# A change to a kernel

A Trainium2 kernel in Tile. Each change is traced through the code before it is run; then its result is given, and at the end why.

## The inputs

From the reference program:

~~~python
D_MODEL = 1024
BATCH = 1
SEQ = 256
DEPTH = 2
HEAD_DIM = 64
EPS = 1e-6
SWA_Q_HEADS = 8
SWA_KV_HEADS = 2
SWA_GROUP = SWA_Q_HEADS // SWA_KV_HEADS
WINDOW = 128
BLOCK = 128
SWA_WIDTH = SWA_Q_HEADS * HEAD_DIM
KV_WIDTH = SWA_KV_HEADS * HEAD_DIM
SSM_WIDTH = D_MODEL // 2
SSM_GROUP_CH = 16
SSM_GROUPS = SSM_WIDTH // SSM_GROUP_CH
SSM_STATE = 64
DT_MIN = 0.001
DT_MAX = 0.1
EVEN_IN = SWA_WIDTH + 2 * KV_WIDTH + SSM_WIDTH
EVEN_MIX = SWA_WIDTH + SSM_WIDTH
SB_HEADS = D_MODEL // HEAD_DIM
SB_WIDTH = SB_HEADS * HEAD_DIM
SB_BLOCK = 128
D_FF = -(-8 * D_MODEL // (3 * 256)) * 256
N_EVEN = (DEPTH + 1) // 2
N_ODD = DEPTH // 2
DEPTH_2 = 1
GLA_HEADS = 4
GLA_DK = 64
GLA_DV = 128
GLA_LOWRANK = 16
GLA_TAU = 16.0
GLA_CHUNK = 64
MOBA_HEADS = 8
MOBA_DH = 64
MOBA_BLOCK = 256
MOBA_TOPK = 3
MOBA_QCHUNK = 128
REL_BUCKETS = 32
REL_MAX_DIST = 128
MEM_LEN = 256
MEM_HEADS = 4
MEM_DH = 128
N_GROUPS = 4
EXPERTS_PER_GROUP = 8
N_EXPERTS = N_GROUPS * EXPERTS_PER_GROUP
def setup_inputs(seed=0):
    out = dict(first_inputs(seed))
    for name, value in second_inputs(seed + 1).items():
        if name != "x":
            out[name + "_2"] = value
    return out
def setup_inputs(seed=0):
    import zlib
    import numpy as np
    out = dict(_drawn_inputs(seed))
    spreads = {}
    factors = {'even_norm': 3.682,
     'q_norm': 5.761,
     'k_norm': 8.0,
     'sinks': 4.31,
     'ssm_a_re': 56.502,
     'ssm_c_im': 2.692,
     'ssm_b_glu': 8.0,
     'odd_norm': 2.729,
     'g_mem_2': 8.0,
     'g_mix_2': 3.109,
     'b_alpha_2': 3.601,
     'g_gla_head_2': 3.69,
     'g_cross_2': 8.0,
     'b_router_group_2': 28.896,
     'b_router_expert_2': 57.288,
     'g_final_2': 8.057,
     'g_moe_2': 8.0,
     'w_router_group_2': 2.77,
     'w_router_expert_2': 2.835}
    for name, (base, spread) in spreads.items():
        noise = np.random.default_rng([zlib.crc32(name.encode()), seed]).standard_normal(out[name].shape)
        drawn = base * np.exp(spread * noise) if base else spread * noise
        out[name] = __import__('jax').numpy.asarray(drawn.astype(out[name].dtype))
    for name, factor in factors.items():
        out[name] = (out[name] * factor).astype(out[name].dtype)
    return out
~~~

## The kernel

This version passes the check below. Parts that the changes do not touch are left out, as marked.

~~~python
import math
from contextlib import ExitStack
import numpy as np
import concourse.bass as bass
import concourse.tile as tile
from concourse import mybir
F32 = mybir.dt.float32
F32R = mybir.dt.float32r
BF16 = mybir.dt.bfloat16
I32 = mybir.dt.int32
AF = mybir.ActivationFunctionType
OP = mybir.AluOpType
AX = mybir.AxisListType
PSUM = bass.MemoryType.PSUM
P = 128
# ... lines 16 to 37 left out
class K:
    def __init__(self, tc, a, out, stop=None):
        self.tc, self.nc, self.a, self.out, self.stop = tc, tc.nc, a, out, stop
        self.ctx = ExitStack()
        self.tg = 0
    def pool(self, name, bufs=1, ctx=None, **kw):
        if kw.get("space") != bass.MemoryType.DRAM:
            kw["reuse_waits"] = "tile"
        return (ctx or self.ctx).enter_context(self.tc.tile_pool(name=name, bufs=bufs, **kw))
    def b8_of(self, pool):
        return lambda: pool.tile([P, 2048], F32, tag="b8", name="b8")
    def b8(self, name, dt=F32):
        self.nt += 1
        t = self.trot[self.nt % len(self.trot)]()
        return t if dt == F32 else t.bitcast(dt)
    def ps(self, name="ps"):
        return self.psum.tile([P, 512], F32, tag="ps", name=name)
    def accs(self, ctx):
        pool = self.pool("acc", 1, ctx, space=PSUM)
        return [[pool.tile([P, 512], F32, name=f"acc{t}{c}") for c in range(2)] for t in range(2)]
    def pa(self, name):
        return self.psa.tile([P, 512], F32, tag="pa", name=name)
    def mm(self, out, lhsT, rhs, start, stop, **kw):
        self.lastmm = self.nc.tensor.matmul(out, lhsT, rhs, start=start, stop=stop, **kw).ins
# ... lines 62 to 69 left out
    def load(self, src):
        n1, n2 = src.shape[1], src.shape[2]
        w = self.wtile(n1, n2)
        with self.after(*self.queue):
            ins = self.nc.sync.dma_start(w, src).ins
        if self.queue:
            self.queue = [ins]
        return w
    def wtile(self, n1, n2):
        self.nw += 1
        return self.wrot[self.nw % len(self.wrot)]().rearrange("p (a b) -> p a b", a=n1)
    def grow(self, name, nw, nh, nt, ctx=None):
        ctx = ctx or self.ctx
        keep = self.wrot, self.hrot, self.trot
        def back():
            self.wrot, self.hrot, self.trot = keep
        ctx.callback(back)
        if nw:
            wpool = self.pool(name + "w", nw, ctx)
            self.wrot, self.nw = [lambda: wpool.tile([P, 2048], F32, tag="w", name="w")] * nw + self.wrot, -1
# ... lines 90 to 92 left out
        if nt:
            self.trot, self.nt = [self.b8_of(self.pool(name + "t", nt, ctx))] * nt + self.trot, -1
    def base(self):
        ctx = ExitStack()
        keep = self.wrot, self.hrot, self.nw, self.nh
        def back():
            self.wrot, self.hrot, self.nw, self.nh = keep
        ctx.callback(back)
        self.wrot, self.hrot, self.nw, self.nh = self.wbase, self.hbase, -1, -1
# ... lines 102 to 105 left out
    def after(self, *ins):
        st = ExitStack()
        for i in ins:
            st.enter_context(self.tc.issue_after(i))
        return st
    def split(self, w):
# ... lines 112 to 115 left out
        with self.after(*self.hold):
            self.last = self.put_split(h, l, w, self.low)
        return h, l
    def load_cols(self, w, c0):
        return self.load(w[:, c0:c0 + 256].rearrange("(k p) n -> p k n", p=P))
    def wcols(self, w, c0):
        t = self.load(w[:, c0:c0 + 256].rearrange("(k p) n -> p k n", p=P))
        return [self.split(t[:, :, f * P:(f + 1) * P]) for f in range(2)]
    def wcolk(self, w, c0):
        t = self.load(w[:, c0:c0 + 256].rearrange("(k p) n -> p k n", p=P))
        return [self.split(t[:, 4 * c:4 * c + 4]) for c in range(2)]
    def wrows(self, w, r0):
        t = self.load(w[r0:r0 + 256, :].rearrange("(k p) n -> p k n", p=P))
        return [self.split(t[:, f:f + 1]) for f in range(2)]
    def wquad(self, w, c0):
        t = self.load(w[:, c0:c0 + 512].rearrange("(k p) n -> p k n", p=P))
# ... lines 132 to 135 left out
    def rsqrt(self, y, v, scale, pool, v2=None):
        V = self.nc.vector
# ... lines 138 to 141 left out
        if v2 is not None:
# ... lines 143 to 146 left out
        V.tensor_scalar(yi, x.bitcast(I32), 1, None, op0=OP.arith_shift_right)
# ... lines 148 to 166 left out
            self.nc.scalar.activation(junk, xt[:, c * 512:(c + 1) * 512], AF.Square, scale=1.0 / 32,
                                      accum_out=ss[:, c:c + 1])
        r = self.small.tile([P, 1], F32, tag="rstd", name="rstd")
        self.rsqrt(r, ss[:, 0:1], None, self.small, ss[:, 1:2])
        return r
# ... lines 172 to 178 stand in the diff
        for k in ks or range(nk):
            if not isinstance(wp, tuple):
                self.mm(out, wp[:, k, fs], xp[:, k], first and k == 0, k == nk - 1)
                continue
            self.mm3(out, (wp[0][:, k, fs], wp[1][:, k, fs]), (xp[0][:, k], xp[1][:, k]),
                     first and k == 0, k == nk - 1, skip_group_check=ks is not None)
    def gemm_ts(self, ps, halves, xp, cs=(0, 1)):
        for c in cs:
            wp = halves[c]
            for t in range(2):
                tk = slice(t * P, (t + 1) * P)
# ... lines 190 to 197 left out
    def ffn(self, x, i):
        nc, a = self.nc, self.a
        V = nc.vector
        wg, wu, wd = a["ffn_w_gate"][i], a["ffn_w_up"][i], a["ffn_w_down"][i]
        n = DFF // 256
        def gate_up(j):
            ld = [self.load_cols(w, j * 256) for w in (wg, wu)]
            return [[self.split(t[:, :, f * P:(f + 1) * P]) for t in ld] for f in range(2)]
        with self.base():
            w0 = gate_up(0)
        nrm = self.norm = Norm(self, x, a["ffn_norm"][i], "fx")
        xp = nrm.xp
        yield
# ... lines 211 to 216 stand in the diff
                return hq[j], self.wrows(wd, j * 256)
            for j in range(n):
                wp = gate_up(j) if j else w0
                ps = [self.ps("gu") for _ in range(2)]
                for ks in ((range(4), range(4, 8)) if j == 0 else (range(8),)):
                    for f in range(2):
                        for c in range(2):
                            self.gemm_ws(ps[f][:, c * S:(c + 1) * S], wp[f][c], xp, ks=ks, first=c == 0)
                            if j + f + c + ks[0] == 0:
# ... lines 226 to 238 left out
                if 0 < j < n - 1:
                    piece = down(j - 1)
                    for t in range(2):
                        self.accumulate(acc, [piece], t, j == 1, False)
            self.nh = -1
            late = [down(n - 2), down(n - 1)]
            self.finish(x, acc, late, False)
# ... lines 246 to 253 stand in the diff
        for c in cs:
            cols = slice(c * 512, (c + 1) * 512)
            for i, (l, w) in enumerate(k):
                if not isinstance(w, tuple):
                    self.mm(acc[t][c], l[:, ts], w[:, 0, cols], first and i == 0, last and i == len(k) - 1)
                    continue
                (lh, ll), (wh, wl) = l, w
                self.mm3(acc[t][c], (lh[:, ts], ll[:, ts]), (wh[:, 0, cols], wl[:, 0, cols]),
                         first and i == 0, last and i == len(k) - 1)
    def out_proj(self, x, pieces, mp, skew=1, hooks=(), acc=None):
        ctx = ExitStack()
        acc = acc or self.accs(ctx)
        n = len(mp) // 2
        late = []
        for j in range(n):
# ... lines 269 to 271 left out
            if j < n - 1 - skew:
                for t in range(2):
                    self.accumulate(acc, [piece], t, j == 0, False)
            else:
                late.append(piece)
        self.finish(x, acc, late, len(late) == n)
        ctx.close()
    def finish(self, x, acc, late, first):
        self.norm = None
        self.pre_next()
        def done(t, c):
            self.residual(x, acc, t, c)
# ... lines 284 to 287 left out
        for i, piece in enumerate(late):
            self.accumulate(acc, [piece], 0, first and i == 0, i == len(late) - 1)
        self.accumulate(acc, late, 1, first, True, (0,))
# ... lines 291 to 293 left out
        self.accumulate(acc, late, 1, first, True, (1,))
        done(1, 1)
    def even(self, x):
        nc, a = self.nc, self.a
        V = nc.vector
        ctx = ExitStack()
# ... lines 300 to 308 left out
        keep = self.wrot
        h = self.hrot[0]
        s5.bd = [h().bitcast(F32).rearrange("p (s b q) -> p s b q", s=16, b=4) for c in range(2)]
        self.wrot, self.nw = [lambda: h().bitcast(F32)] * 2 + self.wbase, -1
# ... lines 313 to 319 left out
        for f in range(2):
            cs = slice(f * P, (f + 1) * P)
            nc.sync.dma_start(tu[0][:, :, cs], w[:, 768:1024][:, cs].rearrange("(k p) n -> p k n", p=P))
        with self.after(self.made):
# ... lines 324 to 334 left out
        xT = self.xtile("l", "ex").rearrange("p (k n) -> p k n", k=8)
        for j in range(4):
# ... lines 337 to 341 left out
            ks = slice(2 * j, 2 * j + 2)
            if j % 2 == 0:
                turned = V.tensor_tensor(xT[:, ks], pv, gc[:, ks, None].to_broadcast([P, 2, S]), op=OP.mult).ins
            else:
                for i in range(2):
                    nc.scalar.activation(xT[:, 2 * j + i], pv[:, i], AF.Copy, scale=gc[:, 2 * j + i:2 * j + i + 1])
        with self.after(turned):
# ... lines 349 to 352 left out
        for j in range(2):
            for f in range(2):
                self.gemm_ws(pu[j][:, f * S:(f + 1) * S], tu[j], xT, f=f)
            if j == 0:
                with self.after(self.lastmm):
# ... lines 358 to 368 left out
        for j in range(3):
            pq = self.pa("qkv")
            wt = self.load_cols(w, j * 256)
            for t in range(2):
                if 2 * j + t == 3:
                    s5.states_in(0)
                    first = self.lastmm
                for k in range(8):
                    with self.after(*([first] if 2 * j + t >= 3 else [])):
                        self.mm(pq[:, t * 256:(t + 1) * 256], xT[:, k, t * P:(t + 1) * P], wt[:, k], k == 0, k == 7)
# ... lines 379 to 400 left out
        self.wrot, self.nw = self.wbase, -1
        wos = [heads_rows(0)]
        wglu = self.load(a["ssm_w_glu"][0].rearrange("(k p) n -> p k n", p=P))
# ... lines 404 to 407 left out
        with self.after(s5.last):
# ... lines 409 to 445 left out
        self.wrot = keep
        hkeep = self.hrot
        self.hrot, self.nh = [lambda: hp.tile([P, 2048], F32R, tag="wh", name="wh")] * 3 + [lambda: keep[0]().bitcast(F32R)], -1
        self.hold = [s5.last]
        late = [[self.split(wt[:, f:f + 1]) for f in range(2)] for wt in wos[2:]]
        self.hrot, self.hold = hkeep, [nxt]
        self.xgbuf = lambda: self.r8("xg")
# ... lines 453 to 458 stand in the diff
        nc = self.nc
        ss = pool.tile([P, 2, 10], F32, tag="qss", name="qss")
        junk = self.junkp.tile([P, 512], BF16, tag="junk", name="junk").bitcast(F32)
        for sq, hs in ((qT, slice(0, 8)), (junk, slice(8, 10))):
            sq = sq.rearrange("p k n -> p (k n)") if hs.start == 0 else sq
# ... lines 464 to 474 left out
        for t in range(2):
            ts = slice(t * P, (t + 1) * P)
# ... lines 477 to 484 left out
            for c in range(2):
                pr = slice(64 * c, 64 * c + 64)
                nc.scalar.activation(kT[pr, :, c, ts], pk[pr, 0:256].rearrange("p (k n) -> p k n", k=2), AF.Copy)
    def swa(self, pool, t, qT, kT, v, sink8, rq, mix):
        nc = self.nc
        ts = slice(t * P, (t + 1) * P)
# ... lines 491 to 506 left out
    def soft_exp(self, pool, s, nh, nk, score, bias, scale, sink8, rq=None):
# ... lines 508 to 513 left out
        for h0 in range(0, nh, per):
# ... lines 515 to 517 left out
            if bias is None:
# ... lines 519 to 527 left out
        if rq is not None:
# ... lines 529 to 532 left out
        if sink8 is not None:
# ... lines 534 to 539 left out
        if sink8 is not None:
# ... lines 541 to 546 left out
    def transpose_p(self, pool, dst, s, den, nh, nk):
# ... lines 548 to 550 left out
        for c in range(0, nh, 4):
            hs = slice(c, c + 4)
# ... lines 553 to 561 left out
    def odd(self, x):
        nc, a = self.nc, self.a
        V = nc.vector
# ... lines 565 to 570 left out
        ctx = ExitStack()
# ... lines 572 to 584 left out
        for c in (0, 2, 4, 5):
            cs = slice(c * P, (c + 1) * P)
            nc.gpsimd.affine_select(out=self.sbmask[:, cs], in_=self.sbmask[:, cs], pattern=[[1, P]],
# ... lines 588 to 621 left out
        for i in range(8):
# ... lines 623 to 635 left out
            for c in range(2):
                pr = slice(64 * c, 64 * c + 64)
# ... lines 638 to 645 left out
        self.out_proj(x, lambda j: self.wrows(wo, j * 256), self.ktiles(mix), hooks=hooks,
                      acc=[[self.ps("acc") for _ in range(2)] for _ in range(2)])
        pctx.close()
        ctx.close()
    def stick(self, pp, q, k, v, mix, i):
        nc = self.nc
        V = nc.vector
# ... lines 653 to 664 left out
        V.scalar_tensor_tensor(sp, zv, 0.0, e, op0=OP.max, op1=OP.add)
        for cs, n in ((slice(512, 768), P), (slice(0, 512), S)):
            d = sp[:, cs].rearrange("p (c n) -> p c n", n=n)[:, :, 0:P]
            V.tensor_tensor(d, d, self.before[:, None, :].to_broadcast([P, 2, P]), op=OP.mult)
            split = self.put_split(sh[:, cs], sl[:, cs], sp[:, cs])
        yield
        for s in (sh, sl):
# ... lines 672 to 674 left out
            self.mm(z1, self.ntri, s1, False, s is sl, skip_group_check=True)
        for s in (sh, sl):
            self.mm(z0, self.ntri, s[:, 0:512], False, s is sl, skip_group_check=True)
# ... lines 678 to 680 left out
        ps = z0
        for par in range(2):
            pr = slice(64 * par, 64 * par + 64)
            hs = slice((2 * i + par) * 64, (2 * i + par) * 64 + 64)
# ... lines 685 to 699 left out
        ps = self.pa("bt")
# ... lines 701 to 707 left out
    def mixer(self, x):
        nc, a = self.nc, self.a
        V, G = nc.vector, nc.gpsimd
# ... lines 711 to 716 left out
        ctx = ExitStack()
# ... lines 718 to 751 left out
        for g in range(2):
            pr = slice(64 * g, 64 * g + 64)
            nc.gpsimd.affine_select(out=self.causal64[pr], in_=self.causal64[pr], pattern=[[1, 64]],
                                    compare_op=OP.is_ge, fill=0.0, base=0, channel_multiplier=-1)
        G.tensor_tensor(self.wr, self.wr, self.gcol[:, :, None].to_broadcast([P, 8, 36]), op=OP.mult)
# ... lines 757 to 777 left out
        ps = self.ps("alr")
# ... lines 779 to 783 left out
        ps = self.ps("la")
# ... lines 785 to 788 left out
        for f in range(2):
            fs = slice(f * S, (f + 1) * S)
# ... lines 791 to 795 left out
        V.scalar_tensor_tensor(la, la, 0.0, d1, op0=OP.min, op1=OP.subtract)
        V.tensor_tensor_scan(cum, self.seg, la, 0.0, op0=OP.mult, op1=OP.add)
# ... lines 798 to 810 left out
        q, qs, ks, kl = [qb[:, i] for i in range(4)]
        V.scalar_tensor_tensor(two(q), two(psk[0]), 0.125, Rb, op0=OP.mult, op1=OP.mult)
        V.tensor_tensor(two(kr), two(psk[1]), Rb, op=OP.mult)
        V.tensor_tensor(ks, kr, e2, op=OP.mult)
        V.tensor_tensor(qs, q, e1, op=OP.mult)
        V.tensor_tensor(kl, kr, e3, op=OP.mult)
        V.tensor_tensor(q, q, e4, op=OP.mult)
        og = mp.tile([P, 2, 4, S], F32R, name="og")
        gla = self.gla(mp, q, qs, ks, kl, vg, rg, e4, og)
# ... lines 820 to 857 left out
        for j in range(2):
            tw = [self.load(wpj[c][:, j * 512:(j + 1) * 512].rearrange("(k p) n -> p k n", p=P))
# ... lines 860 to 874 left out
        self.hrot, self.nh = [self.hrot[-1]] * 4 + [lambda v=v: v().bitcast(F32R) for v in self.trot[2:5]], -1
# ... lines 876 to 879 left out
    def moba(self, pool, t, qm, km, vm, bias, om):
        nk = P * (t + 1)
        ts = slice(t * P, (t + 1) * P)
        def score(o, h):
            pr = slice(64 * (h % 2), 64 * (h % 2) + 64)
# ... lines 885 to 888 left out
        ps = self.pa("mo")
# ... lines 890 to 896 left out
    def gla(self, mp, qe, qs, ks, kl, vg, rg, e4, og):
        nc = self.nc
        V = nc.vector
        def tok(t, f, n):
            return slice(f * S + (2 * t + n) * 64, f * S + (2 * t + n) * 64 + 64)
        att = []
        for par in range(2):
            pr = slice(64 * par, 64 * par + 64)
            ps = self.pa(f"ga{par}")
            pv = ps[:, 0:256].rearrange("p (t f c) -> p t f c", t=2, f=2)
            for t in range(2):
                for f in range(2):
                    for n in range(2):
                        sl = tok(t, f, n)
                        self.mm(pv[64 * n:64 * n + 64, t, f], ks[pr, sl], qs[pr, sl], True, True)
# ... lines 912 to 915 left out
        ps = self.pa("klT")
# ... lines 917 to 924 left out
        for n in range(3):
            t, cp = divmod(n, 2)
            cr = slice(64 * cp, 64 * cp + 64)
            for f in range(2):
                for par in range(2):
                    h = 2 * f + par
                    self.mm(pk[cp][64 * par:64 * par + 64, t * 256 + f * P:t * 256 + (f + 1) * P],
# ... lines 932 to 934 left out
        for n in (1, 2):
            t, cp = divmod(n, 2)
            for f in range(2):
                last = f * S + n * 64 + 63
                V.scalar_tensor_tensor(st[:, n, f], st[:, n - 1, f], e4[:, last:last + 1],
                                       pk[cp][:, t * 256 + f * P:t * 256 + (f + 1) * P],
# ... lines 941 to 944 left out
        for t in range(2):
            ps = self.pa("gi")
            for h in range(4):
                for n in range(2):
                    cr = slice(64 * n, 64 * n + 64)
# ... lines 950 to 952 left out
        for par in range(2):
            pr = slice(64 * par, 64 * par + 64)
            ps = self.pa("gx")
            pv = ps.rearrange("p (t f n) -> p t f n", t=2, f=2)
            for n in (1, 2, 3):
                t, cp = divmod(n, 2)
                for f in range(2):
                    self.mm(pv[64 * cp:64 * cp + 64, t, f], qe[pr, f * S + n * 64:f * S + n * 64 + 64],
# ... lines 961 to 971 left out
        for t in range(2):
            hs = slice(4 * t, 4 * t + 4)
# ... lines 974 to 976 left out
        for t in range(2):
# ... lines 978 to 980 left out
            sl = slice(t * P, (t + 1) * P)
            self.put_split(og[:, 0, :, sl], og[:, 1, :, sl], ps.rearrange("p (k n) -> p k n", k=4))
        yield
    def mem_norm(self):
        nc, a = self.nc, self.a
        self.memctx = ExitStack()
        self.early = [self.pool("e0", 1, side="right")]
        mem = self.early[0].tile([P, 2048], F32, tag="w", name="mem").rearrange("p (t n) -> p t n", t=2)
# ... lines 989 to 996 left out
        self.early.append(self.pool("e1", 1, side="right"))
# ... lines 998 to 1008 left out
    def mem(self, x):
        nc, a = self.nc, self.a
        V = nc.vector
# ... lines 1012 to 1021 left out
        ctx = ExitStack()
        self.grow("ch", 0, 4, 0, ctx)
# ... lines 1024 to 1033 left out
        lo = [self.load(wo[j * 256:(j + 1) * 256].rearrange("(k p) n -> p k n", p=P)) for j in range(2)]
# ... lines 1035 to 1074 left out
    def cross(self, pool, b, t, qT, k, v, om):
        ts = slice(t * P, (t + 1) * P)
# ... lines 1077 to 1082 left out
        ps = self.pa("co")
# ... lines 1084 to 1086 left out
        self.put_split(om[:, 0, :, ts], om[:, 1, :, ts], ps.rearrange("p (k n) -> p k n", k=4))
    def moe_loads(self):
        self.early = [lambda v=v: v.tile([P, 2048], F32, tag="w", name="w") for v in self.early] + [self.trot[-1]]
        self.first = []
        for i, w in enumerate(self.early):
            w = w().rearrange("p (k n) -> p k n", k=4)
# ... lines 1093 to 1099 stand in the diff
        V = self.nc.vector
        c = pool.tile([P, 2, n], F32, name="fo_c", tag=f"fo_c{n}")
        o = pool.tile([P, 2, n], F32, name=name)
        V.tensor_tensor_scan(c.rearrange("p t n -> p (t n)"), seg[:, 0:2 * n], ge.rearrange("p t n -> p (t n)"), 0.0,
                             op0=OP.mult, op1=OP.add)
        V.scalar_tensor_tensor(o, c, 1.0, ge, op0=OP.is_equal, op1=OP.mult)
# ... lines 1106 to 1108 left out
        V = nc.vector
# ... lines 1110 to 1118 left out
        V.tensor_reduce(m1, groups(el), axis=AX.X, op=OP.max)
        V.tensor_reduce(gm, gl, axis=AX.X, op=OP.max)
        V.tensor_tensor(groups(e32), groups(el), over(m1, 8), op=OP.is_ge)
        V.tensor_tensor(ge, gl, over(gm, 4), op=OP.is_ge)
# ... lines 1123 to 1125 left out
        V.tensor_reduce(m2, groups(em), axis=AX.X, op=OP.max)
        V.tensor_tensor(groups(o1), groups(o1), over(og, 8), op=OP.mult)
        V.tensor_tensor(groups(e32), groups(em), over(m2, 8), op=OP.is_ge)
        o2 = self.first_of(pool, e32, seg8, 32, "o2")
        V.tensor_tensor(groups(o2), groups(o2), over(og, 8), op=OP.mult)
        A, Wt = pool.tile([P, 2, 32], BF16, name="A"), t2("Wt", 32)
        V.tensor_tensor(A, o1, o2, op=OP.add)
# ... lines 1133 to 1139 left out
        V.tensor_tensor(p2, m2, m1, op=OP.subtract)
        nc.scalar.activation(p2, p2, AF.Exp)
        V.tensor_scalar(d, p2, 1.0, None, op0=OP.add)
        V.reciprocal(d, d)
        V.tensor_tensor(d, d, over(gs, 4), op=OP.mult)
        V.tensor_tensor(p2, d, p2, op=OP.mult)
        V.tensor_tensor(groups(Wt), groups(o1), over(d, 8), op=OP.mult)
        V.tensor_tensor(groups(o2), groups(o2), over(p2, 8), op=OP.mult)
        V.tensor_tensor(Wt, Wt, o2, op=OP.add)
        yield Wt
    def moe(self, x):
# ... lines 1151 to 1156 stand in the diff
        wr, br = self.wr, self.br
        yield
        ctx = ExitStack()
        b = self.wbase[0]
        self.queue = [self.lastdma]
        def w1(i):
            pool = self.pool(f"moew{i}", 1, ctx)
            return lambda: pool.tile([P, 2048], F32, tag="w", name="w")
# ... lines 1165 to 1172 stand in the diff
        seg4 = mp.tile([P, 8], F32)
        seg8 = mp.tile([P, 64], F32)
        for q, n in ((seg4, 4), (seg8, 8)):
            nc.gpsimd.memset(q, 1.0)
            nc.gpsimd.memset(q.rearrange("p (m n) -> p m n", n=n)[:, :, 0:1], 0.0)
        lg = mp.tile([P, 2, 36], F32, name="lg")
        pl = [self.ps("rt") for _ in range(2)]
        for t in range(2):
# ... lines 1181 to 1183 left out
            for k in range(8):
                self.mm(pl[t][:, 0:36], xT[:, k, t * P:(t + 1) * P], wr[:, k], k == 0, k == 7)
        warm = self.ps("warm")
        with self.after(self.lastmm):
# ... lines 1188 to 1193 left out
        ps = self.ps("rk")
        self.mm(ps[:, 0:64], self.before, A.rearrange("p t n -> p (t n)"), True, False)
        self.mm(ps[:, 32:64], self.ones16, A[:, 0], False, True)
        with self.after(self.lastmm):
            self.warm(warm, 5)
        rk = mp.tile([P, 2, 32], F32, name="rk")
# ... lines 1200 to 1206 stand in the diff
        def over(m, p):
            return m[:, :, 4 * p:4 * p + 4, None].to_broadcast([P, 2, 4, CAP])
        def gather(p):
            oh[p] = mp.tile([P, 2, P], F32, tag=f"oh{p % 2}", name="oh")
            V.tensor_tensor(four(oh[p]), io[:, None, None].to_broadcast([P, 2, 4, CAP]), over(rk, p), op=OP.is_equal)
            self.lastoh = V.tensor_tensor(oh[p], oh[p], r[:, :, None].to_broadcast([P, 2, P]), op=OP.mult).ins
            xe = mp.tile([P, 8, P], F32, tag="xe", name="xe")
            yield xe
            n = 4 if p else 2
            for c in range(2):
                for k0 in range(4 * c, 4 * c + 4, n):
                    ps = self.ps("xg")[:, 0:n * P].rearrange("p (k n) -> p k n", k=n)
                    for i in range(n):
# ... lines 1220 to 1226 stand in the diff
            ow = oh.pop(p)
            V.tensor_tensor(four(ow), four(ow), over(Wt, p), op=OP.mult)
            ps = self.ps("owT")
            for t in range(2):
                nc.tensor.transpose(ps[:, t * P:(t + 1) * P], ow[:, t], self.ident)
            ot = mp.tile([P, 2, P], F32, tag="ot", name="ot")
            V.tensor_copy(ot, ps[:, 0:256].rearrange("p (t n) -> p t n", t=2))
            return ot
        def pieces(src):
            return [self.first.pop(0) if self.first else self.load(v) for v in src]
# ... lines 1237 to 1239 left out
        xe = next(nxt)
        next(nxt)
        ri = mp.tile([P, 2], F32, name="ri")
        with self.after(self.lastxe):
            V.reciprocal(ri, r)
            Wr = next(routes)
        Wt = mp.tile([P, 2, 32], F32, name="Wr")
# ... lines 1247 to 1252 stand in the diff
                ps = self.ps("gu")
                for c in range(2):
                    ch = pieces([self.in_rows(w[4 * p + i], c) for i in range(4)])
                    for k in range(4):
                        for i in range(4):
                            self.mm(ps[CAP * i:CAP * i + CAP, :], part(xe, 4 * c + k, i), ch[i][:, k],
                                    c == 0 and k == 0, c == 1 and k == 3, tile_position=(0, CAP * i))
                    next(nxt, None)
                hs.append(ps)
            s = y[:, 0]
            nc.scalar.activation(s, hs[0], AF.Silu)
            sk = y[:, 1].rearrange("s (k p) -> s k p", k=4)
            turn = "s (p k) -> s k p"
            V.tensor_tensor(sk, s.rearrange(turn, k=4), hs[1].rearrange(turn, k=4), op=OP.mult)
            ot = scatter(p)
            if not last:
                nxt = gather(p + 1)
                xe = next(nxt)
                next(nxt)
# ... lines 1272 to 1278 stand in the diff
            ps = self.ps("hT")
            for f in range(4):
                nc.tensor.transpose(ps[:, f * P:(f + 1) * P], sk[:, f], self.ident)
            hT = mp.tile([P, 4, P], F32, tag="hT", name="hT")
            nc.scalar.activation(hT, ps.rearrange("p (f n) -> p f n", f=4), AF.Copy)
            yps = [None, None]
            def down(h, k, ch, kk):
                if yps[h] is None:
                    yps[h] = self.ps("y")
                for i in range(4):
                    self.mm(yps[h][CAP * i:CAP * i + CAP, :], part(hT, k, i), ch[i][:, kk],
                            k == 0, k == 3, tile_position=(0, CAP * i))
            def back(h):
                if h == 0 or last:
# ... lines 1293 to 1300 stand in the diff
                    for h in range(2):
                        down(h, 2 * c + k, [v[:, :, h * 512:(h + 1) * 512] for v in ch], k)
# ... lines 1303 to 1317 stand in the diff
        pctx.close()
        self.spill(x, xo, nrm, r, rk, A, Wr, mp, gf, o)
        ctx.close()
    def final_gain(self):
        nc = self.nc
        w = self.wtile(2, D)
        row = self.a["g_final_2"]
        nc.sync.dma_start(w[0:1, 1], row.rearrange("(o n) -> o n", o=1))
        for c in range(2):
            cs = slice(c * 512, (c + 1) * 512)
            ps = self.ps("gf")
            self.mm(ps, self.ones[0:1], w[0:1, 1, cs], True, True)
            nc.scalar.activation(w[:, 0, cs], ps, AF.Copy)
        return w[:, 0]
# ... lines 1332 to 1334 left out
    def final_second(self, x, g, o, fin):
        nc = self.nc
        V = nc.vector
# ... lines 1338 to 1341 left out
        for t in range(2):
            with self.after(fin.root):
                nc.scalar.activation(o[:, t, 0:512], o[:, t, 0:512], AF.Copy, scale=fin.r[:, t:t + 1])
            nc.sync.dma_start(self.out[0, t * P:(t + 1) * P, :], o[:, t])
    def spill(self, x, xo, nrm, r, rk, A, Wt, mp, gf, o):
        nc, a, tc = self.nc, self.a, self.tc
        V = nc.vector
        ps = self.ps("cnt")
# ... lines 1350 to 1356 left out
        wg, wu, wd = (a[n][0] for n in ("w_exp_gate_2", "w_exp_up_2", "w_exp_down_2"))
        with tc.If(most > CAP):
            with tc.tile_pool(name="spd", bufs=1, space=bass.MemoryType.DRAM) as dp:
# ... lines 1360 to 1364 left out
                xT = self.wtile(8, S)
                for t in range(2):
                    for c in range(2):
# ... lines 1368 to 1371 left out
                        ks = slice(4 * c, 4 * c + 4)
                        V.tensor_tensor(xT[:, ks, t * P:(t + 1) * P], ps.rearrange("p (k n) -> p k n", k=4),
                                        self.gcol[:, ks, None].to_broadcast([P, 4, P]), op=OP.mult)
                hT = self.wtile(8, S)
                hT, up = hT[:, 0:4], hT[:, 4]
                cg = [self.wtile(4, 512) for _ in range(2)]
                cd = [self.wtile(2, D) for _ in range(2)]
                with tc.For_i(0, 32) as e:
                    we = mp.tile([P, 2, 1], F32, name="we")
                    nc.sync.dma_start(we, dw[:, :, bass.ds(e, 1)])
# ... lines 1382 to 1388 stand in the diff
                                self.mm(ps[:, 0:S], cg[k // 4][:, k % 4, f * P:(f + 1) * P], xT[:, k],
                                        k == 0, k == 7)
                            if i == 0:
                                V.tensor_tensor(hT[:, f], ps[:, 0:S], R, op=OP.mult)
                                nc.scalar.activation(hT[:, f], hT[:, f], AF.Silu)
                            else:
                                V.tensor_tensor(up, ps[:, 0:S], R, op=OP.mult)
                                V.tensor_tensor(hT[:, f], hT[:, f], up, op=OP.mult)
                    for c in range(2):
                        nc.sync.dma_start(cd[c], wd[bass.ds(e, 1), c * 256:(c + 1) * 256, :]
                                          .rearrange("o (k p) n -> p (o k) n", p=P))
                    for t in range(2):
                        for c in range(2):
# ... lines 1402 to 1405 left out
                            xs = xo[:, t, c * 512:(c + 1) * 512]
                            V.scalar_tensor_tensor(xs, y, we[:, t], xs, op0=OP.mult, op1=OP.add)
                fin = Norm(self, xo, None, None, (), pool=mp)
                for t in range(2):
                    self.final_first(xo, gf, o, fin, t)
                self.final_second(xo, gf, o, fin)
# ... lines 1412 to 1414 left out
    def consts(self):
        nc = self.nc
        cp = self.cpool
        self.ones = cp.tile([P, P], F32, name="ones")
        nc.vector.memset(self.ones, 1.0)
        self.ident = cp.tile([P, P], F32, name="ident")
# ... lines 1421 to 1423 left out
    def late_consts(self):
        nc = self.nc
        cp = self.pool("late", side="right")
        self.ones16 = cp.tile([P, P], BF16, name="ones16")
        nc.gpsimd.memset(self.ones16, 1.0)
        self.before = cp.tile([P, P], BF16, name="before")
        nc.gpsimd.memset(self.before, 1.0)
        nc.gpsimd.affine_select(out=self.before, in_=self.before, pattern=[[1, P]], compare_op=OP.is_gt,
# ... lines 1432 to 1443 stand in the diff
    def run(self):
        nc, a = self.nc, self.a
        self.cpool = self.pool("const")
        self.small = self.pool("small", 2)
# ... lines 1448 to 1455 stand in the diff
        self.psum = self.pool("psum", 4, space=PSUM)
        x = self.cpool.tile([P, 2, D], F32, name="x")
        self.consts()
        self.nrm, self.nrm2 = [self.pool(name, 1, side="right") for name in ("nrm", "nrm2")]
        stages = [("ffn0", self.ffn(x, 0)), ("odd", self.odd(x)), ("ffn1", self.ffn(x, 1)), ("mixer", self.mixer(x)),
                  ("mem", self.mem(x)),
# ... lines 1462 to 1470 left out
        self.trot = [self.b8_of(self.pool(f"bt{i}", 1, side="right")) for i in range(2)]
        self.xgbuf = self.trot[0]
# ... lines 1473 to 1483 left out
class Norm:
    def __init__(self, k, x, g_row, name, xp=None, g=None, pool=None):
        self.k, self.x, self.pool = k, x, pool or k.nrm
        self.g = k.gain(g_row) if g is None and g_row is not None else g
        self.xp = k.xT_pair(name) if xp is None else xp
        self.xg, self.kept = None, False
        self.r, self.q, self.fast = None, [None, None], False
    def part(self, t, c):
        k = self.k
        cs = slice(c * 512, (c + 1) * 512)
        if self.g is not None:
            if self.xg is None or (t, c) == (1, 1) and not self.kept:
                self.xg = k.xgbuf().rearrange("p (t n) -> p t n", t=2)
            k.nc.vector.tensor_tensor(self.xg[:, t, cs], self.x[:, t, cs], self.g[:, cs], op=OP.mult)
        xg = self.x if self.xg is None else self.xg
        ps = k.ps("psT")
        for i in range(4):
            k.turned = k.nc.tensor.transpose(ps[:, i * P:(i + 1) * P], xg[:, t, (4 * c + i) * P:(4 * c + i + 1) * P], k.ident).ins
        sl = (slice(None), slice(4 * c, 4 * c + 4), slice(t * P, (t + 1) * P))
# ... lines 1503 to 1505 left out
        else:
            ins = k.put_split(self.xp[0][sl], self.xp[1][sl], pv)
            if self.pool is k.nrm:
# ... lines 1509 to 1513 left out
        V = nc.vector
# ... lines 1515 to 1524 left out
    def rms_part(self, t, c):
        k, nc, pool = self.k, self.k.nc, self.pool
        V = nc.vector
        if self.r is None:
# ... lines 1529 to 1540 left out
        V.tensor_scalar(u, y, y, v, op0=OP.mult, op1=OP.mult)
# ... lines 1542 to 1544 left out
        V = nc.vector
# ... lines 1546 to 1548 left out
        ps = k.ps("R")
# ... lines 1550 to 1556 left out
class S5:
# ... lines 1558 to 1569 left out
    def zeros(self):
# ... lines 1571 to 1576 left out
        KT = k.xtile("h", "KT")
# ... lines 1578 to 1604 left out
        V = self.nc.vector
# ... lines 1606 to 1616 left out
        V = nc.vector
# ... lines 1618 to 1620 left out
        ps = k.pa("s5p")
# ... lines 1622 to 1628 left out
        V.tensor_tensor(th, ai, dt, op=OP.mult)
        V.tensor_tensor(adt, ar, dt, op=OP.mult)
# ... lines 1631 to 1658 left out
        V.tensor_tensor(t1, t1, t2, op=OP.add)
# ... lines 1660 to 1668 left out
        V.tensor_tensor(self.mag4, mag, mag, op=OP.mult)
        V.tensor_tensor(self.mag4, self.mag4, self.mag4, op=OP.mult)
# ... lines 1671 to 1676 left out
    def inputs(self):
        nc, bn, bd = self.nc, self.bn, self.bd
        V = nc.vector
# ... lines 1680 to 1682 left out
        for p in range(4):
# ... lines 1684 to 1687 left out
            for g in range(2):
                pr = slice(64 * g, 64 * g + 64)
# ... lines 1690 to 1707 left out
        V = nc.vector
# ... lines 1709 to 1724 left out
        k, V = self.k, self.nc.vector
# ... lines 1726 to 1728 left out
    def factors(self):
        nc, k, sp = self.nc, self.k, self.sp
        self.cd = cd = sp.tile([P, 2, 16, 16], F32, name="cd")
        for c in range(2):
# ... lines 1733 to 1737 left out
            for g in range(2):
                pr = slice(64 * g, 64 * g + 64)
                nc.scalar.activation(cd[pr, c].rearrange("p (j t) q -> p j t q", j=4), pv[pr, g], AF.Copy,
                                     scale=1.0 - 2.0 * c)
        ps = k.pa("s5d")
# ... lines 1743 to 1745 left out
    def outputs(self):
        nc, k = self.nc, self.k
        V = nc.vector
# ... lines 1749 to 1751 left out
        for i in range(5):
# ... lines 1753 to 1756 left out
            for g in range(2):
                pr = slice(64 * g, 64 * g + 64)
                qs = slice(16 * g, 16 * g + 16)
                V.tensor_tensor(Q[pr, :, :, i, qs], v1[pr], v2[pr], op=OP.add)
    def direct(self):
        nc, k, Q, KT = self.nc, self.k, self.Q, self.KT
        for s4 in range(4):
# ... lines 1764 to 1771 left out
            ss = slice(4 * s4, 4 * s4 + 4)
            for b in range(4):
                pr = slice(32 * b, 32 * b + 32)
                nc.scalar.activation(KT[pr, ss, b:4], pk[pr, :, b:4], AF.Copy)
    def shuffle(self, uT):
        k, V = self.k, self.nc.vector
# ... lines 1778 to 1798 left out
    def scan(self, j):
        nc, k = self.nc, self.k
        V = nc.vector
# ... lines 1802 to 1815 left out
        self.last = V.tensor_tensor(Gs[:, 1], A[:, 1, 1], A[:, 0, 0], op=OP.add).ins
# ... lines 1817 to 1831 left out
    def gate(self, wglu, bglu, mix):
        nc, k = self.nc, self.k
        V = nc.vector
# ... lines 1835 to 1852 left out
        for f in range(4):
# ... lines 1854 to 1858 left out
            last = k.put_split(mix[:, 0, f].rearrange("p (a b) -> p b a", b=4),
                               mix[:, 1, f].rearrange("p (a b) -> p b a", b=4), sg.rearrange("p (b a) -> p b a", b=4))
        return last[0]
_INS = ["x", "even_norm", "even_w_in", "q_norm", "k_norm", "sinks", "ssm_a_re", "ssm_a_im", "ssm_b_re",
# ... lines 1863 to 1865 left out
        "w_proj_gla_2", "w_proj_moba_2", "w_out_2", "g_cross_2", "w_cq_2", "w_ckv_2", "w_co_2", "g_moe_2",
        "w_router_group_2", "b_router_group_2", "w_router_expert_2", "b_router_expert_2", "w_exp_gate_2",
# ... lines 1868 to 1887 left out
~~~

## The check

Each version is built for the chip and then run in the instruction-level simulator with its race detector on. The run must end, and the outputs must be finite and agree with the reference within bounds. A version can fail by a data race, a semaphore race, a deadlock, NaN or inf, wrong values, a read of memory that it has not written, or a refusal by the build. The simulator fills memory that was never written with NaN and refuses most reads of bytes that still belong to an earlier tile. Tile gives a tile its slot at its first write; tiles of one tag take their slots in the order in which the code first writes them, while other ready work may be reordered; a deadlock over slots is found when the kernel is built.

## Change 1, to the kernel above

~~~diff
--- before.py
+++ after.py
@@ -172,7 +172,7 @@
     def xT_pair(self, name):
         return tuple(self.xtile(c, name + c, F32R).rearrange("p (k n) -> p k n", k=8) for c in "hl")
     def xtile(self, c, name, dt=F32):
-        t = self.xpool.tile([P, 2080], F32, tag="xT" + c, name=name)[:, 16:2064]
+        t = self.xpool.tile([P, 2048], F32, tag="xT" + c, name=name)
         return t if dt == F32 else t.bitcast(dt)
     def gemm_ws(self, out, wp, xp, nk=8, f=0, ks=None, first=True, M=P):
         fs = slice(f * P, f * P + M)
@@ -211,6 +211,7 @@
         with ExitStack() as ctx:
             acc = self.accs(ctx)
             self.grow(f"f{i}", 3, 5, 0, ctx)
+            self.gap(448, ctx)
             hp = self.pool(f"ffn{i}", 5, ctx)
             hq = [[] for _ in range(n)]
             def down(j):
@@ -246,8 +247,12 @@
     def ktiles(self, m):
         return [(m[0][:, k], m[1][:, k]) for k in range(m[0].shape[1])]
     def residual(self, x, acc, t, c):
-        xs = x[:, t, c * 512:(c + 1) * 512]
-        self.nc.vector.tensor_tensor(xs, xs, acc[t][c], op=OP.add)
+        xs, a = x[:, t, c * 512:(c + 1) * 512], acc[t][c]
+        o = xs
+        if self.turned_x is not None:
+            o = self.turned_x[:, t, c * 512:(c + 1) * 512].rearrange("p (k q) -> p k q", k=4)
+            xs, a = [v.rearrange("p (q k) -> p k q", k=4) for v in (xs, a)]
+        self.nc.vector.tensor_tensor(o, xs, a, op=OP.add)
     def accumulate(self, acc, pieces, t, first, last, cs=(0, 1)):
         ts = slice(t * P, (t + 1) * P)
         k = [(lhs[f], wp[f]) for lhs, wp in pieces for f in range(len(lhs))]
@@ -453,6 +458,8 @@
         self.out_proj(x, lambda j: late[j - 2] if j > 1 else [wos[j][:, f:f + 1] for f in range(2)],
                       [mixa[:, k] for k in range(4)] + [(mixb[:, 0, k], mixb[:, 1, k]) for k in range(4)])
         ctx.close()
+    def gap(self, n, ctx=None):
+        self.pool("gap", 1, ctx).tile([P, n // 4], F32, name="gap")
     def r8(self, name):
         return self.rot.tile([P, 2048], F32, tag="r8", name=name)
     def qk_norm(self, pool, qk, qg, qT, kT, rq):
@@ -1093,7 +1100,7 @@
             self.nc.sync.dma_start(w, self.in_rows(self.a["w_exp_gate_2"][0][i], 0))
             self.first.append(w)
     def in_rows(self, w, c):
-        return w.rearrange("(p c k) n -> c p k n", c=2, k=4)[c]
+        return w[512 * c:512 * c + 512].rearrange("(p k) n -> p k n", k=4)
     def out_rows(self, w, c):
         return w.rearrange("(p c k) n -> c p k n", c=2, k=2)[c]
     def first_of(self, pool, ge, seg, n, name):
@@ -1151,6 +1158,8 @@
         nc, a = self.nc, self.a
         V = nc.vector
         wg, wu, wd = (a[n][0] for n in ("w_exp_gate_2", "w_exp_up_2", "w_exp_down_2"))
+        x0 = x.rearrange("p t n -> p (t n)")
+        self.turned_x = x = self.xtile("l", "x").rearrange("p (t n) -> p t n", t=2)
         xT = self.xtile("h", "rT").rearrange("p (k n) -> p k n", k=8)
         nrm = self.norm = Norm(self, x, None, None, [xT])
         nrm.fast = True
@@ -1165,8 +1174,8 @@
         mw = [w1(i) for i in range(9)]
         mp = self.pool("moe", 1, ctx)
         hb = [lambda: self.hbpool.tile([P, 2048], F32, tag="wh", name="w")] * 2
-        self.wrot = (self.early + self.trot[:1] + [b, lambda: self.xtile("l", "w"), b, b, lambda: self.xtile("h", "w")]
-                     + hb + mw[4:5] + hb + [mw[i] for i in (8, 7, 0, 3, 2, 1, 5, 6)])
+        self.wrot = (self.early + self.trot[:1] + [b, b, b] + hb + mw[4:5] + hb
+                     + [mw[i] for i in (8, 7, 0, 3, 2, 1, 5, 6)] + [lambda: x0, lambda: self.xtile("h", "w")])
         self.nw = 2
         io = mp.tile([P, CAP], F32)
         nc.gpsimd.iota(io, pattern=[[1, CAP]], base=1, channel_multiplier=0, allow_small_or_imprecise_dtypes=True)
@@ -1200,7 +1209,7 @@
         V.scalar_tensor_tensor(rk, ps[:, 0:64].rearrange("p (t n) -> p t n", t=2), 1.0, A, op0=OP.add, op1=OP.mult)
         pctx = ExitStack()
         acc = self.accs(pctx)
-        xk = x.rearrange("s t (p k) -> s t k p", k=8)
+        xk = x.rearrange("p t (k n) -> p t k n", k=8)
         oh = {}
         def four(m):
             return m.rearrange("p t (i n) -> p t i n", i=4)
@@ -1220,7 +1229,7 @@
                         for t in range(2):
                             self.mm(ps[:, i], xk[:, t, k0 + i], oh[p][:, t], t == 0, t == 1)
                     ks = slice(k0, k0 + n)
-                    self.lastxe = V.tensor_tensor(xe[:, ks], ps, self.gcol8[:, ks, None].to_broadcast([P, n, P]),
+                    self.lastxe = V.tensor_tensor(xe[:, ks], ps, self.gcol[:, ks, None].to_broadcast([P, n, P]),
                                                   op=OP.mult).ins
                 yield
         def scatter(p):
@@ -1247,6 +1256,8 @@
         V.tensor_tensor(Wt, Wr, ri[:, :, None].to_broadcast([P, 2, 32]), op=OP.mult)
         for p in range(8):
             last = p == 7
+            if last:
+                gf = self.final_gain()
             y = self.gpool.tile([P, 2, 512], F32, tag="gain", name="y")
             hs = []
             for w in (wg, wu):
@@ -1272,7 +1283,6 @@
                 next(nxt)
             else:
                 self.tc.keep_in_program_order(nc.scalar.preload_act_table_set("sqrt_and_others"))
-                gf = self.final_gain()
                 o = self.wtile(2, D)
                 xo = self.wtile(2, D)
                 fin = Norm(self, xo, None, None, (), pool=mp)
@@ -1293,8 +1303,8 @@
                     nc.scalar.activation(y[:, h], yps[h], AF.Copy)
                 else:
                     V.tensor_copy(y[:, h], yps[h])
-                for t in range(2):
-                    self.mm(acc[t][h], ot[:, t], y[:, h], p == 0, last)
+            def put(h, t):
+                self.mm(acc[t][h], ot[:, t], y[:, h], p == 0, last)
             for c in range(1 if last else 2):
                 ch = pieces([self.out_rows(wd[4 * p + i], c) for i in range(4)])
                 for k in range(2):
@@ -1303,15 +1313,27 @@
             if not last:
                 for h in range(2):
                     back(h)
+                    for t in range(2):
+                        put(h, t)
                 continue
             for h in range(2):
                 cs = slice(h * 512, (h + 1) * 512)
-                for k in range(2, 4):
-                    ch = self.load(wd[4 * p:4 * p + 4, :, cs].rearrange("i (p k) n -> k p i n", k=4)[k])
-                    down(h, k, [ch[:, i:i + 1] for i in range(4)], 0)
+                ch = [self.load(wd[4 * p:4 * p + 4, :, cs].rearrange("i (p k) n -> k p i n", k=4)[k])
+                      for k in range(2, 4)]
+                for k in range(2):
+                    down(h, k + 2, [ch[k][:, i:i + 1] for i in range(4)], 0)
+                    if h:
+                        with self.after(self.lastmm):
+                            put(0, k)
                 back(h)
+            for h in range(2):
+                cs = slice(h * 512, (h + 1) * 512)
                 for t in range(2):
-                    V.tensor_tensor(xo[:, t, cs], x[:, t, cs], acc[t][h], op=OP.add)
+                    if h:
+                        put(h, t)
+                    V.tensor_tensor(xo[:, t, cs].rearrange("p (q k) -> p q k", k=4),
+                                    x[:, t, cs].rearrange("p (k q) -> p q k", k=4),
+                                    acc[t][h].rearrange("p (q k) -> p q k", k=4), op=OP.add)
                     if h == 0:
                         self.final_first(xo, gf, o, fin, t)
             self.final_second(xo, gf, o, fin)
@@ -1382,7 +1404,7 @@
                     for i, w in enumerate((wg, wu)):
                         for c in range(2):
                             nc.sync.dma_start(cg[c], w[bass.ds(e, 1), c * 512:(c + 1) * 512, :]
-                                              .rearrange("o (k p) n -> p (o k) n", p=P))
+                                              .rearrange("o (p k) n -> p (o k) n", k=4))
                         for f in range(4):
                             ps = self.ps("spg")
                             for k in range(8):
@@ -1432,12 +1454,13 @@
                                 fill=0.0, base=0, channel_multiplier=-1)
         a = self.a
         self.wr = cp.tile([P, 8, 36], F32, name="wr")
-        nc.gpsimd.dma_start(self.wr[:, :, 0:4], a["w_router_group_2"][0].rearrange("(k p) n -> p k n", p=P))
-        nc.gpsimd.dma_start(self.wr[:, :, 4:36], a["w_router_expert_2"][0].rearrange("(k p) n -> p k n", p=P))
+        for c in range(2):
+            nc.gpsimd.dma_start(self.wr[:, 4 * c:4 * c + 4, 0:4], self.in_rows(a["w_router_group_2"][0], c))
+        for c in range(2):
+            nc.gpsimd.dma_start(self.wr[:, 4 * c:4 * c + 4, 4:36], self.in_rows(a["w_router_expert_2"][0], c))
         self.gcol = cp.tile([P, 8], F32, name="gcol")
-        nc.gpsimd.dma_start(self.gcol, a["g_moe_2"][0].rearrange("(k p) -> p k", p=P))
-        self.gcol8 = cp.tile([P, 8], F32, name="gcol8")
-        nc.gpsimd.dma_start(self.gcol8, a["g_moe_2"][0].rearrange("(p k) -> p k", k=8))
+        nc.gpsimd.dma_start(self.gcol.rearrange("p (c k) -> p c k", c=2),
+                            a["g_moe_2"][0].rearrange("(c p k) -> p c k", c=2, k=4))
         self.br = cp.tile([P, 36], F32, name="br")
         nc.gpsimd.dma_start(self.br[:, 0:4], self.bcast_row(a["b_router_group_2"][0], 4))
         nc.gpsimd.dma_start(self.br[:, 4:36], self.bcast_row(a["b_router_expert_2"][0], 32))
@@ -1448,8 +1471,10 @@
         self.gpool = self.pool("gain", 1)
         self.junkp = self.pool("junk", 1)
         self.xpool = self.pool("xT", 1)
+        self.gap(320)
         self.nw = self.nh = self.nt = 0
         self.hold, self.low, self.queue = [], None, []
+        self.turned_x = None
         self.wrot, self.hrot, self.trot = [], [], []
         self.grow("a", 3, 4, 0)
         self.wbase, self.hbase, self.hbpool = self.wrot, self.hrot, self.hpool
~~~

### Trace

1. The hunks, in order.
- `xtile`: the tile shrinks from [P, 2080] to [P, 2048], tags "xTh" and "xTl", pool `xT` with one buffer.
- `ffn`: `gap(448, ctx)` before the `hp` pool.
- `residual`: when `turned_x` is set, the sum goes permuted into `turned_x` and not into `x`.
- `gap`: a new one-buffer pool with a tile that nothing writes.
- `in_rows`: half c, partition p, index k now means row 512c+4p+k.
- `moe` head: `x0` aliases the old `x`, and `x` becomes a tile of tag "xTl".
- `wrot`: the "xTl" entry goes, while `x0` and "xTh" move to the end.
- `xk` and `gcol`: contiguous k-tiles, and `gcol` replaces `gcol8`.
- `final_gain` moves to the top of trip p = 7.
- `put` is split from `back`, and the last trip is reordered over `acc[t][h]` and `yps`.
- `xo` is written with the permutation undone.
- `spill`: the gate and up loads use `(p k)`.
- `late_consts`: `wr` and `gcol` load in the new order.
- `run`: `gap(320)` and `turned_x = None`.

2. Does the permutation agree everywhere? In `residual`, `o` is viewed as `p (k q) -> p k q` and `xs`, `a` as `p (q k) -> p k q`, with k=4. Turned column 512c+128k+q therefore holds feature 512c+4q+k.
- K-tile 4c+k of `xk`, or of the transposed `xT`, has feature 512c+4p+k on partition p.
- `in_rows` gives row 512c+4p+k, consumed as `part(xe, 4 * c + k, i), ch[i][:, k]`.
- `wr[:, 4c:4c+4]` uses `in_rows`, and `gcol[p, 4c+k]` is `g[512c+4p+k]`.
- At c=1, p=3, k=2 every operand names feature 526.
- `G.tensor_tensor(self.wr, self.wr, self.gcol...)` multiplies matching features.

The layouts match.

3. Is `xo` back in natural order? `xo` is viewed as `p (q k) -> p q k`, so element (q, k) is column 4q+k. `x` is viewed as `p (k q) -> p q k`, which is turned column 128k+q and so feature 4q+k. `acc` holds natural `wd` columns. All three views have shape [P, 128, 4], one input is in PSUM, and the dtype is fp32, so the VectorE operands are legal. `final_first` then reads a natural `xo` against `gf`.

4. Who writes `turned_x` before its first read, and is it set too early? `turned_x` is set in the part of `moe` before its `yield`. `finish` calls `self.pre_next()` before `done(t, c)`, and `done` calls `residual`. The printed calls cover `done(1, 1)`; the others stand in left-out lines. `Norm(self, x, None, None, [xT])` is built on the new `x`, so its transposes read what `residual` has just written. The body of `pre_next` is left out. `self.norm = None` precedes it and the next stage's head sets `self.norm`, which places the head of `moe` in the preceding stage's `finish`. Earlier stages see `turned_x` as None.

5. Does the new "xTl" tile find a slot? The tag has one slot. The earlier holder is the low half of the `mem` stage's `xT_pair`, and the slot is taken at the first `residual` write. That write follows the output projection, whose left operands are `om` tiles. No printed line reads the old low half afterwards. `x` then holds "xTl" to the end, and the hunk removes `lambda: self.xtile("l", "w")` from `wrot`, so nothing else asks for that tag. No cycle appears here.

6. How many entries does `wrot` have? The old list has 3+1+5+2+1+2+8 = 22 and the new one 3+1+3+2+1+2+8+2 = 22. Here `self.early` has three entries, from pools e0, e1 and `trot[-1]`. New indices: 0-2 early, 3 trot, 4-6 `b`, 7-8 `hb`, 9 `mw[4]`, 10-11 `hb`, 12-19 `mw`, 20 `x0`, 21 "xTh". With `nw = 2` the first load takes index 3.

7. Where do the loads land?
- Each trip takes 8 gate, 8 up and 8 down pieces.
- Trip 0 pops three from `self.first`, so it makes 21 loads, nw 3 to 23, and `x0` is first used at nw 20.
- Trip p ends at nw 23+24p, so trip 6 ends at 167.
- Trip 3 runs nw 72 to 95 and meets `x0` at 86.
- `x0` is one persistent tile, so each load into it is a write after the reads of the previous weights. Tile orders that pair from the tile's access history.
- The old contents of `x0` were last read by `residual`, and `moe`, `spill` and `xo` all use the turned `x`.

The reuse of `x0` is ordered and destroys nothing live.

8. Trip 7: does a long-lived tile lose its slot?
- `gf` takes nw 168, index 14, which is `mw[0]`. Its slot recurs at 190.
- Gate and up take 169 to 184.
- `o` takes 185, index 9, `mw[4]`. `xo` takes 186, index 10, `hb`.
- The four down pieces take 187 to 190.

Load 190 has index 14 again, since 190 − 176 = 14. This count needs a recheck, because it would put a new tile on the slot of `gf`.

9. The recheck. The passing order gave `gf` 184, `o` 185 and `xo` 186. The old index of `mw[4]` is 3+1+5+2 = 11, so `o` had index 9, which was `hb`. The total is fixed by the printed lines: 3 + 21 loads in trip 0, `nw = 2`, and an increment before use. Lines 1165 to 1172 are printed in full and set nothing else. An unknown remains: lines 1181 to 1183, 1188 to 1193 and 1237 to 1239, among others, are left out, and nothing printed there calls `wtile`. The `moe_loads` loop fills `self.first` once per entry of `self.early`, which gives three when both e0 and e1 are present. The modulus is 22 whatever the offset, provided the list has 22 entries. From `gf` onward come 16 gate and up loads, `o`, `xo` and 4 down pieces, so the last down piece is allocation gf+22 and returns to the same list index for any starting `nw`.

10. Is that entry a single slot? Index 14 is the third of `(8, 7, 0, ...)`, a pool made by `self.pool(f"moew{i}", 1, ctx)` with tag "w" and one buffer. `gf` is first written at the top of trip 7. It is read by `final_first(xo, gf, o, fin, t)`, by `final_second` and by `spill`. The fourth down piece `ch[3]` needs that slot for its DMA, so it waits for the release of `gf`. That release depends on `final_first`, which needs `xo`, `acc`, `put`, `y` and `yps`. `yps` needs `down(...)` on `ch[3]`. The chain closes on itself. With only two entries in `self.early` the list would have 21 entries, trip 6 would end at 168, and `gf` at 169 would take index 1. It would recur at gf+21, the third down piece, so the cycle would remain.

11. The remaining places.
- Each `put(h, t)` is issued once in trip 7: `put(0, 0)` and `put(0, 1)` after `back(0)`, and `put(1, t)` after `back(1)`, with the start flag only at p = 0.
- The `spill` loads give row 512c+4p+k against a transposed turned `x`.
- The gaps add at most 768 bytes per partition, against 256 saved. The total cannot be formed, and the Trainium skill does not say how an unwritten tile is treated.

12. Weighing. Layouts, operand rules and accumulation flags close. The slot cycle between `gf` and the fourth down piece of trip 7 follows from the printed count and does not depend on the schedule. An unwritten gap tile or a space refusal is only possible. The forecast is a deadlock over the `moew0` slot, found when the kernel is built.

Verdict before the run: it deadlocks (chance of passing: 14 in 100).

### Result

The version deadlocked.

~~~text
DeadlockException: Deadlock detected!
Tile w_10757 (needed by I-10758, InstDMACopy from kernel.py::74) is waiting for a slot of tag 'w' (without tag= or offset=, a tile's tag is its name) of pool 'moew0' (bufs=1); all of that tag's slots are held by w_10627.
If the tiles on a line above must be live at the same time, raise bufs= for their tag or give some of them another tag.
  line 1909, in kernel: with tile.TileContext(nc) as tc:
~~~

## Trying a fix

Step 10 found this fault: `w_10627` is `gf` in `moew0`, and `w_10757` is the `load` 22 allocations later. The hoisted `final_gain` set it off. A repair must keep `gf` off every slot taken before its last read; allocating it beside `o` and `xo` needs no extra space.

~~~diff
--- before.py
+++ after.py
@@ -1257,6 +1257,4 @@
         for p in range(8):
             last = p == 7
-            if last:
-                gf = self.final_gain()
             y = self.gpool.tile([P, 2, 512], F32, tag="gain", name="y")
             hs = []
@@ -1284,4 +1282,5 @@
             else:
                 self.tc.keep_in_program_order(nc.scalar.preload_act_table_set("sqrt_and_others"))
+                gf = self.final_gain()
                 o = self.wtile(2, D)
                 xo = self.wtile(2, D)
~~~

By the trace's count, gate and up take 168 to 183, `gf`, `o` and `xo` 184 to 186, the eight down loads 187 to 194, and `spill` 195 to 200. None reaches 206, where `gf`'s index recurs. `gf` and `xo` now share `hbpool`, whose buffer count, likely four, is left out. A value error or race hidden by the deadlock remains possible, but the layouts agree and no space is added. Chance of passing: 83 in 100.

The patched version passed the check.

The run confirms that the slot cycle is gone and that no second fault appeared; the patched version was not run on a chip. The patch cures the fault without added order. It puts `final_gain` back beside `o` and `xo`, where it stood, and keeps every other hunk of the change. The `hbpool` buffer count was a guess at left-out lines, and the count for `spill` assumes that its left-out lines make no `wtile` call. The try asks for more than the rule does: `gf` may share a slot with a later tile on which its last read does not depend, directly or through other waits. No printed place shows another such slip.

## Why change 1 failed

The deciding rule comes from the message: a tile waits for a slot of its tag until the holder is released, which here means after its last read. A later tile on which that read depends must therefore not need the same slot.

Before the change, `final_gain` ran after the gate and up loads and took allocation 184, index 8, the "xTh" entry. Ten allocations followed it before `spill`, so that index did not return in time to matter.

On a chip. The build stops while the instructions are being ordered, so no program exists and nothing reaches a chip.

The trace in hindsight. Steps 8 to 10 decided it, and their count holds. Step 8 lists four down pieces, and step 9 calls the fourth the last; the four loads at allocations 191 to 194 follow them and do not alter the cycle. Step 1 says that `x0` moves to the end of `wrot`, but that entry is new. The 256 bytes saved in step 11 count only the two `xT` tags and leave out the 32 bytes per partition of the removed `gcol8`. Step 4 rested on the left-out body of `pre_next`, step 5 on unprinted readers of the old "xTl" tile, step 9 on left-out lines making no `wtile` call, and step 10 on left-out lines of `final_first` and `final_second` reading `gf`. The pool name in the message agrees with the count. The patched version differs only in where `final_gain` is called, which settles for the check the doubts of step 11 on the unwritten gap tiles and on space.

To carry over. When a long-lived tile drawn from a rotating list of slots is moved, or the list changes, count the allocations between its first write and its last read. If a later tile needs its slot before that read, no other slot of the tag comes free, and the read depends on that later tile, the slots deadlock.
